# A change to a kernel

A Trainium2 kernel in raw Bass. Each change is traced through the code before it is run; then its result is given, and at the end why.

## The inputs

From the reference program:

~~~python
D_MODEL = 1024
BATCH = 1
SEQ = 256
DEPTH = 2
D_FF = 2816
NORM_EPS = 1e-6
LRU_WIDTH = 512
LRU_HEADS = 8
LRU_HEAD_DIM = LRU_WIDTH // LRU_HEADS
LRU_CONV_WIDTH = 4
LRU_C = 8.0
MLA_HEADS = 8
QK_NOPE_DIM = 64
QK_ROPE_DIM = 32
V_HEAD_DIM = 64
Q_LORA_RANK = 384
KV_LORA_RANK = 256
ROPE_THETA = 10000.0
Q_BLOCK = 128
CONV_CH = 512
CONV_WIDTH = 31
N_BRANCH = 3
IN_A = 2 * LRU_WIDTH
IN_B = Q_LORA_RANK + KV_LORA_RANK + QK_ROPE_DIM
IN_C = 2 * CONV_CH
IN_G = N_BRANCH * D_MODEL
D_IN = IN_A + IN_B + IN_C + IN_G
MAX_POS_OFFSET = 4096
HEAD_DIM = 64
FOX_HEADS = 4
NSA_HEADS = 8
NSA_KV_GROUPS = 2
DIL_HEADS = 4
MIX_WIDTH = (FOX_HEADS + NSA_HEADS + DIL_HEADS) * HEAD_DIM
DIL_PATTERNS = ((128, 1), (512, 4), (2048, 16))
ROPE_THETA_2 = 500000.0
ROPE_DIM = HEAD_DIM // 4
CMP_BLOCK = 32
CMP_STRIDE = 16
CMP_HIDDEN = 4 * HEAD_DIM
SEL_BLOCK = 64
SEL_TOPK = 16
NSA_WINDOW = 512
CONV_WIDTH_2 = 3
RMS_EPS = 1e-6
NEG_INF = -1e30
FORCE_SCORE = 1e9
N_IN = sum(IN_SPLITS)
def setup_inputs(seed=0):
    out = dict(first_inputs(seed))
    for name, value in second_inputs(seed + 1).items():
        if name != "x":
            out[name + "_2"] = value
    return out
def setup_inputs(seed=0):
    import zlib
    import numpy as np
    out = dict(_drawn_inputs(seed))
    spreads = {}
    factors = {'ffn1_norm': 3.328,
     'lru_b_gate': 32.303,
     'q_norm': 8.0,
     'kv_norm': 5.043,
     'conv_ln_g': 2.842,
     'ffn2_norm': 3.959,
     'b_nsa_gate_2': 8.0,
     'cmp_pos_k_2': 4.987,
     'conv_b_2': 4.937,
     'conv_ln_b': 5.925,
     'conv_b_out': 3.657}
    for name, (base, spread) in spreads.items():
        noise = np.random.default_rng([zlib.crc32(name.encode()), seed]).standard_normal(out[name].shape)
        drawn = base * np.exp(spread * noise) if base else spread * noise
        out[name] = __import__('jax').numpy.asarray(drawn.astype(out[name].dtype))
    for name, factor in factors.items():
        out[name] = (out[name] * factor).astype(out[name].dtype)
    return out
~~~

## The kernel

This version passes the check below. Parts that the changes do not touch are left out, as marked.

~~~python
import concourse.bass as bass
from concourse import mybir
from contextlib import ExitStack
import numpy as np
F32 = mybir.dt.float32
F32R = mybir.dt.float32r
I32 = mybir.dt.int32
ACT = mybir.ActivationFunctionType
ALU = mybir.AluOpType
AX = mybir.AxisListType
T = 256
P = 128
D = 1024
KT = D // P
DEPTH = 2
FF = 2816
FT = FF // P
# ... lines 18 to 21 left out
AHEAD = 3
EPS = 1e-6
# ... lines 24 to 40 left out
QKV_HEADS, NOPE, ROPE, VD = 8, 64, 32, 64
MLA_SCALE = (NOPE + ROPE) ** -0.5
CONV_TAPS, LRU_TAPS = 31, 4
def columns(fields):
    at, out = 0, {}
    for name, n in fields:
        out[name] = at
        at += n
    return out, at
# ... lines 50 to 68 stand in the diff
            s.append(("stat_mu", 0))
        if u == LN_AFTER:
            s.append(("stat_ln", 0))
    return s + [("C", t) for t in range(8)] + [("O", i) for i in range(5)]
# ... lines 73 to 80 stand in the diff
class Groups:
    def __init__(self, steps, freer=FREER, fixed=FIXED_BANK):
        self.mark, self.bank, self.freer = {}, {}, {}
        marks = 0
        self.freed_until, main, last, self.before = {"a": 0, "v": 0}, 0, {}, {}
        for kind, i in steps:
# ... lines 87 to 108 left out
        self.marks, self.last = marks, last
class Signal:
    def __init__(self, sem, per, ahead=0):
        self.sem, self.per, self.ahead = sem, per, ahead
# ... lines 113 to 120 left out
    last = {("lr", 0): ("li", 1), ("uq", 0): ("uq", 1), ("uq", 2): ("uq", 3), ("uk", 0): ("uv", 1)}
# ... lines 122 to 126 left out
FOX_HEADS, NSA_HEADS, DIL_HEADS, HD = 4, 8, 4, 64
GROUPS = 2
ATTN_SCALE = HD ** -0.5
CMP_BLOCK, CMP_STRIDE = 32, 16
N_CMP = (T - CMP_BLOCK) // CMP_STRIDE + 1
SLOT = 16
DIL_PATTERNS = ((128, 1), (512, 4), (2048, 16))
ROPE2_HALF = 8
# ... lines 135 to 179 left out
    out += [mark["up0", j] for j in range(FT)]
    return out + [mark["down0", t] - 1 + half for t in range(KT) for half in range(2)]
# ... lines 182 to 188 stand in the diff
        def sbuf(name, shape, dt=F32, stack=ctx):
            return stack.enter_context(nc.sbuf_tensor(name, shape, dt))
# ... lines 191 to 196 left out
        const = sbuf("const", [P, NCONST])
        vec = sbuf("vec", [P, NVEC])
        scr = sbuf("scr", [P, KT, T])
        sq = sbuf("sq", [P, 2, T])
# ... lines 201 to 206 stand in the diff
        eps_col = const[:, CONST["eps"]:CONST["eps"] + 1]
        tiny_col = const[:, CONST["tiny"]:CONST["tiny"] + 1]
        with ExitStack() as phase:
            hid_hi = sbuf("hid_hi", [P, FT, T], F32R, phase)
            hid_lo = sbuf("hid_lo", [P, FT, T], F32R, phase)
            silu = sbuf("silu", [P, 2, T], F32, phase)
            hid = sbuf("hid", [P, 2, T], F32, phase)
# ... lines 214 to 250 left out
        lat_acc = q1[:, 6:8].rearrange("p a t -> p (a t)")
        ratio = pad_r[:, :, LRU_TAPS - 1:]
# ... lines 253 to 260 stand in the diff
            h1 = sbuf("h1", [P, 4, 2 * SLOT], F32, phase)
            h_rep = sbuf("h_rep", [P, 2, 4, 2 * SLOT], F32, phase)
# ... lines 263 to 281 left out
        banks = [ctx.enter_context(nc.psum_tensor(f"bank{b}", [P, 512], F32)) for b in range(8)]
        def col(name, n=0, at=VEC1, rows=slice(0, P)):
            return vec[rows, at[name] + n:at[name] + n + 1]
        def signal(name, per=0, ahead=0):
            return Signal(ctx.enter_context(nc.semaphore(name)), per, ahead)
# ... lines 287 to 292 left out
        class Work:
# ... lines 294 to 298 left out
            def out(self, group):
                return banks[self.g.bank[group]]
            def done(self, layer, group, more=0):
                return self.done_sem(layer, self.g.mark[group] + more)
            def bank_free(self, layer, group):
                before = self.g.before[group]
                wrapped = before is None
                before = before or self.g.last[self.g.bank[group]]
                who, n = self.g.freer[before]
                s = self.freed[who]
                return s(layer, n - s.per) if wrapped else s(layer, n)
            def wait_banks_free(self, pe, layer, groups, taken=()):
# ... lines 311 to 319 left out
                for who, n in latest.items():
                    pe.wait_ge(*self.freed[who](layer, n))
            def freed_sem(self, group):
                return self.freed[self.g.freer[group][0]].sem
# ... lines 324 to 327 left out
        first = Stream("1", UNITS1, used_marks1(work1.g.mark))
        consts_in = signal("consts_in")
# ... lines 330 to 337 stand in the diff
                self.sq_ready = signal(f"sq_ready_{tag}", norms * KT)
                self.sq_summed = signal(f"sq_summed_{tag}", norms * KT, ahead=1)
# ... lines 340 to 347 left out
        vec_full = signal("vec_full", 16)
        vec_free = signal("vec_free", 2, ahead=1)
# ... lines 350 to 386 left out
        o_hi_ready = signal("o_hi_ready", 4)
        work2 = Work("2", layer_steps2(), FREER2, FIXED_BANK2)
        second = Stream("2", UNITS2, used_marks2(work2.g.mark))
# ... lines 390 to 396 stand in the diff
        x_new = signal("x_new", 2 * KT)
        rotated = signal("rotated", 6)
# ... lines 399 to 419 left out
        hid2_made = signal("hid2_made", FT)
        silu2_ready = signal("silu2_ready", FT)
        hid2_hi_ready = signal("hid2_hi_ready", FT)
        hid2_ready = signal("hid2_ready", FT)
        def load_unit(sp, st, l, s, src, more=0):
# ... lines 425 to 427 left out
        def split_hi(act, st, work, l, s, more=0, half=0, floor=0):
            n, before = st.units[s] * P, s - SPLIT_SLOTS
            act.wait_ge(*st.raw_full[s % RAW_SLOTS](l, half * 16 + 16 * (s // RAW_SLOTS + 1)))
            if before >= 0 or floor:
                act.wait_ge(*work.done_sem(l, more + max(st.used[before] if before >= 0 else 0, floor)))
            else:
                act.wait_ge(*work.done_sem(l, st.used[before] - work.g.marks))
            act.activation(w_hi[:, s % SPLIT_SLOTS, 0:n], raw[:, s % RAW_SLOTS, 0:n], ACT.Copy).then_inc(st.hi_ready.sem, 1)
        def split_lo(dve, st, l, s, more=0):
            n = st.units[s] * P
            dve.wait_ge(*st.hi_ready(l, more + (s + 1)))
            dve.tensor_tensor(w_lo[:, s % SPLIT_SLOTS, 0:n], raw[:, s % RAW_SLOTS, 0:n],
                              w_hi[:, s % SPLIT_SLOTS, 0:n].bitcast(F32), ALU.subtract).then_inc(st.lo_ready.sem, 1)
        class Splitter:
            def __init__(self, one, units):
                self.one, self.next, self.units = one, 0, units
            def until(self, s):
                while self.next <= min(s, self.units - 1):
                    self.one(self.next)
                    self.next += 1
# ... lines 448 to 453 left out
        def first_products(pe, nm, l, m, outs):
            for k in range(KT):
                pe.wait_ge(*nm.h_hi_ready(l, KT * m + k + 1))
# ... lines 457 to 460 left out
            for k in range(KT):
                pe.wait_ge(*nm.h_ready(l, KT * m + k + 1))
# ... lines 463 to 471 left out
        def norm_pe(pe, work, nm, l, n):
            pe.wait_ge(*nm.sq_summed(l, KT * n + KT))
            pe.wait_ge(*work.bank_free(l, ("stat", n)))
            out = work.out(("stat", n))[:, 0:T]
# ... lines 476 to 481 stand in the diff
            act.activation(std[:], work.out(("stat", n))[:, 0:T], ACT.Ln, scale=1.0 / D, bias=eps_col)
            act.drain().then_inc(work.freed_sem(("stat", n)), 1)
            act.activation(std[:], std[:], ACT.Exp, scale=-0.5).then_inc(nm.std_ready.sem, 1)
        def norm_act_split(act, nm, l, m):
            for t in range(KT):
                act.wait_ge(*nm.normed(l, KT * m + t + 1))
                act.activation(h_hi[:, t], scr[:, t], ACT.Copy).then_inc(nm.h_hi_ready.sem, 1)
        def norm_dve(dve, nm, l, n, m, gains):
            dve.wait_ge(*nm.std_ready(l, n + 1))
            for t in range(KT):
                dve.scalar_tensor_tensor(scr[:, t], x[:, t], gains(t), std[:], ALU.mult, ALU.mult).then_inc(nm.normed.sem, 1)
            for t in range(KT):
                dve.wait_ge(*nm.h_hi_ready(l, KT * m + t + 1))
                dve.tensor_tensor(h_lo[:, t], scr[:, t], h_hi[:, t].bitcast(F32), ALU.subtract).then_inc(nm.h_ready.sem, 1)
        def square(act, nm, l, k, src, parity):
            act.wait_ge(*nm.sq_summed(l, k - 2))
            act.activation(sq[:, parity], src, ACT.Square).then_inc(nm.sq_ready.sem, 1)
        def sum_squares(pool, nm, l, first_k):
            pool.drain()
            pool.wait_ge(*nm.sq_ready(l, first_k + 1))
            pool.tensor_tensor(acc[:], sq[:, 0], sq[:, 1], ALU.add).then_inc(nm.sq_summed.sem, 2)
            for t in range(2, KT - 1):
                pool.drain()
                pool.wait_ge(*nm.sq_ready(l, first_k + t))
                pool.tensor_tensor(acc[:], acc[:], sq[:, t % 2], ALU.add).then_inc(nm.sq_summed.sem, 2 if t == KT - 2 else 1)
# ... lines 507 to 543 left out
        def ffn_act(act, l, w, at, n, split):
            up, down, st, work = f"up{w}", f"down{w}", first, work1
            def gated(j, more, parity, split_next):
                bank = banks[j % 4]
                act.wait_ge(*work.done(l, (up, 0), more + j))
                act.activation(silu[:, parity], bank[:, 0:T], ACT.Silu).then_inc(silu_ready.sem, 1)
                split_next()
                act.wait_ge(*work.taken(l, (up, 0), more + j))
                act.activation(hid_hi[:, more + j], hid[:, parity], ACT.Copy).then_inc(hid_hi_ready.sem, 1)
            floor = work.g.mark[up, 0] - 1
# ... lines 554 to 573 left out
        def ffn_dve(dve, l, w, at, n, split):
            up, down, st, work = f"up{w}", f"down{w}", first, work1
            def gated(j, more, parity, split_next):
                bank = banks[j % 4]
                dve.wait_ge(*silu_ready(l, more + (w * FT + j + 1)))
                dve.tensor_tensor(hid[:, parity], silu[:, parity], bank[:, T:2 * T], ALU.mult).then_inc(work.freed["v"].sem, 1)
                split_next()
                dve.wait_ge(*hid_hi_ready(l, more + (w * FT + j + 1)))
                dve.tensor_tensor(hid_lo[:, more + j], hid[:, parity], hid_hi[:, more + j].bitcast(F32),
                                  ALU.subtract).then_inc(hid_ready.sem, 1)
# ... lines 584 to 619 left out
        def values_pe(pe, out, v, probs_t, parity, start=True):
# ... lines 621 to 638 left out
        def softmax_dve_sums(dve, row, parity, ready, signal_, gates=None):
            dve.wait_ge(*ready)
            inv = row[:, 8 * parity + 4:8 * parity + 6]
# ... lines 642 to 646 left out
        def softmax_act_norm(act, probs, row, parity, ready, signal_):
            act.wait_ge(*ready)
            act.activation(probs[:, parity, 0:P], probs[:, parity, 0:P], ACT.Identity,
                           scale=row[:, 8 * parity + 4:8 * parity + 5])
            act.activation(probs[:, parity, P:384], probs[:, parity, P:384], ACT.Identity,
                           scale=row[:, 8 * parity + 5:8 * parity + 6]).then_inc(signal_.sem, 1)
# ... lines 653 to 753 left out
        def mixer1_act(act, l, split):
            st, work = first, work1
            for kind, i in EVAC1:
# ... lines 757 to 765 left out
                if kind == "pb":
                    act.wait_ge(*work.done(l, g))
                    for half in range(2):
                        t, src = 2 * i + half, out[:, half * T:half * T + T]
# ... lines 770 to 858 left out
                elif kind == "stat_ln":
# ... lines 860 to 869 left out
                    act.activation(cv_hi[:], conv[:], ACT.Copy).then_inc(cv_hi_ready.sem, 1)
# ... lines 871 to 877 left out
        def log1p_series(dve, e, out, s, s2):
# ... lines 879 to 887 left out
            for n in (13, 11, 9, 7, 5, 3, 1):
# ... lines 889 to 891 left out
                dve.tensor_scalar(out, out, 1.0 / n, None, ALU.add)
            dve.drain()
            dve.tensor_tensor(out, out, s, ALU.mult)
# ... lines 895 to 907 stand in the diff
                        else:
                            last = dve.scalar_tensor_tensor(conv[:, t], glu[:, t, j:j + T], w, conv[:, t], ALU.mult, ALU.add)
                        if j == CONV_TAPS - 1 and t == 3:
# ... lines 911 to 915 left out
            def convolve(n):
                for _ in range(n):
                    next(tap, None)
            for kind, i in EVAC1:
# ... lines 920 to 951 left out
                elif g == ("li", 1):
                    dve.wait_ge(*decay_ready(l, 1))
                    dve.tensor_tensor(r_g[:], ratio, r_g[:], ALU.subtract).then_inc(ratio_ready.sem, 1)
# ... lines 955 to 964 left out
                elif kind == "stat_lat":
# ... lines 966 to 972 left out
                    dve.tensor_tensor(lat_lo[:], lat[:], lat_hi[:].bitcast(F32), ALU.subtract).then_inc(lat_split.sem, 1)
                    dve.wait_ge(*ya_hi_ready(l, 1))
                    dve.tensor_tensor(ya_lo[:], xa[:], ya_hi[:].bitcast(F32), ALU.subtract).then_inc(ya_split.sem, 1)
                elif kind == "pc":
                    dve.wait_ge(*sig_ready(l, i + 1))
                    dve.scalar_tensor_tensor(glu[:, i, CONV_TAPS - 1:], out[:, 0:T], col("b_pc", i), gate[:, i % 2],
                                             ALU.add, ALU.mult).then_inc(work.freed_sem(g), 1)
# ... lines 980 to 985 stand in the diff
                    dve.wait_ge(*q_nope_ready(l, i + 1))
# ... lines 987 to 992 left out
                    dve.tensor_tensor(q1[64:96, 2 * i:2 * i + 2], a, b, ALU.add).then_inc(q_ready.sem, 1)
# ... lines 994 to 1002 left out
                elif kind == "V":
                    dve.wait_ge(*o_hi_ready(l, i + 1))
                    dve.tensor_tensor(o1_lo[:, i], out[:, 0:T], o1_hi[:, i].bitcast(F32), ALU.subtract).then_inc(work.freed_sem(g), 1)
# ... lines 1006 to 1053 left out
        def c2(name, n=0, rows=slice(0, P), width=1):
            return const2[rows, CONST2[name] + n:CONST2[name] + n + width]
        def v2(name, n=0, rows=slice(0, P), width=1):
            return vec[rows, bass.ds(n + VEC2[name], width)]
# ... lines 1058 to 1173 left out
        def mixer2_act(act, l, split):
            st, work = second, work2
            for kind, i in STEPS2:
# ... lines 1177 to 1204 left out
                elif kind == "vb":
                    act.activation(v2b[:, i], out[:, 0:VB_COLS], ACT.Copy).then_inc(work.freed_sem(g), 1)
# ... lines 1207 to 1211 left out
                elif kind == "c2":
                    act.activation(v_cmp[:], out[:, P:P + HD], ACT.Copy)
                    act.activation(k_cmp[0:64, 0:SLOT], out[0:64, 0:SLOT], ACT.Copy)
                    act.activation(k_cmp[64:P, SLOT:2 * SLOT], out[64:P, 0:SLOT], ACT.Copy).then_inc(work.freed_sem(g), 1)
                    act.wait_ge(*forget_abs(l, 1))
                    act.activation(decay[:, 2], decay[:, 1], ACT.Exp, scale=-1.0).then_inc(forget_exp.sem, 1)
# ... lines 1218 to 1220 left out
                elif kind == "TC":
                    act.activation(p_cmp_t[:], out[:, 0:T], ACT.Copy).then_inc(work.freed_sem(g), 1)
# ... lines 1223 to 1225 left out
                elif kind == "T":
                    if i >= 2:
                        act.wait_ge(*work.done(l, ("W" if i - 2 in LAST_OF_TILE else "V", i - 2)))
                    act.activation(probs_t2[:, i % 2, :], out[:, 0:384], ACT.Copy).then_inc(work.freed_sem(g), 1)
                elif kind == "W":
                    act.activation(o2_hi[:, tile_of(i)], out[:, 0:T], ACT.Copy).then_inc(o2_hi_ready.sem, 1)
                elif kind == "O":
# ... lines 1233 to 1239 stand in the diff
            dve.memset(k_cmp[:], 0.0)
            dve.memset(win[:], 0.0).then_inc(win_cleared.sem, 1)
            for kind, i in STEPS2:
# ... lines 1243 to 1246 left out
                if kind == "R":
# ... lines 1248 to 1254 left out
                    dve.tensor_tensor(rot, out[:, 0:width].rearrange("p (a t) -> p a t", t=T), wide(sin2), ALU.mult).then_inc(work.freed_sem(g), 1)
                    dve.tensor_tensor(part, part, wide(cos2), ALU.mult)
                    dve.drain()
                    dve.tensor_tensor(part, part, rot, ALU.add).then_inc(rotated.sem, 1)
                    if i == 1:
# ... lines 1260 to 1265 left out
                        dve.tensor_tensor(win_lo[:], win[:], win_hi[:].bitcast(F32), ALU.subtract).then_inc(win_split.sem, 1)
# ... lines 1267 to 1291 left out
                elif kind == "SC":
# ... lines 1293 to 1295 left out
                    src = out[:, 0:2 * NSA_HEADS * SLOT].rearrange("p (h n) -> p h n", n=SLOT)
# ... lines 1297 to 1306 left out
                        dve.tensor_tensor(per_q(p_cmp, q), per_q(p_cmp, q), mask("cmp_keep", q), ALU.mult)
# ... lines 1308 to 1335 left out
                elif kind == "W":
                    n = TILE_DONE.index(i)
# ... lines 1338 to 1350 stand in the diff
                act.wait_ge(*x_new(l, KT * m + t + 1))
                square(act, n2, l, KT * (n + 1) + t + 1, x[:, t], t % 2)
        def ffn2_act(act, l, split):
            up, down, st, work, at = "up0", "down0", second, work2, FFN2_AT
# ... lines 1355 to 1382 stand in the diff
                        split_hi(act, st, work, l, base + 2 * g + e, it * 4, it * 2)
                    output(g, it * 2)
            split.next = base + 12
            split.until(base + 2 * 7)
            output(6, 0)
            output(7, 0)
# ... lines 1389 to 1396 stand in the diff
                        part = into[:, parity, back:T]
                        last = dve.scalar_tensor_tensor(part, out[:, half * T:half * T + T - back], wcol(more + j, half, 2 - back),
                                                        part, ALU.mult, ALU.add)
                    if back == 1:
# ... lines 1401 to 1417 stand in the diff
                    split_lo(dve, st, l, base + u, it * 4)
            split.next = base + 12
            split.until(len(st.units) - 1)
        MAGIC = 1.5 * 2 ** 23
        def rotary_dve(dve, table, pos, whole, freq, phase, done):
            dve.tensor_scalar(table, pos, freq, None, ALU.mult)
            dve.drain()
            dve.tensor_scalar(whole, table, phase, 1.0 / TWO_PI, ALU.add, ALU.mult)
            dve.drain()
            dve.tensor_scalar(whole, whole, MAGIC, None, ALU.add)
            dve.drain()
            dve.tensor_scalar(whole, whole, -MAGIC, None, ALU.add)
            for part in (6.28125, 0.0019350051879882812, 3.019915981956753e-07):
                dve.drain()
                dve.scalar_tensor_tensor(table, whole, -part, table, ALU.mult, ALU.add)
            dve.drain()
            dve.tensor_scalar(table, table, phase, 3.1415925, ALU.add, ALU.min)
# ... lines 1435 to 1442 stand in the diff
        def stream(w, units, at, l, count=1):
            start = sum(units[:at]) * BLOCK
            n = units[at] * BLOCK
            view = w[l, start:start + n * count].rearrange("(u p n) -> u p n", p=P, n=units[at] * P)
            return view
# ... lines 1448 to 1456 stand in the diff
                for at in (0, FFN1_AT):
                    if at:
                        for s in range(MIX1_AT, FFN1_AT):
                            load_unit(sp, first, l, s, stream(io["w1"], UNITS1, s, l)[0])
                    load_loop(sp, first, l, stream(io["w1"], UNITS1, at, l, FT), at, FT, 16)
# ... lines 1462 to 1468 stand in the diff
                sp.wait_ge(*vec2_free(l, 0))
                sp.dma_start(vec[:, 0:NVEC2], io["vec2"][l]).then_inc(vec2_full.sem, 16)
                for s in range(FFN2_AT):
                    load_unit(sp, second, l, s, stream(io["w2"], UNITS2, s, l)[0])
                load_loop(sp, second, l, stream(io["w2"], UNITS2, FFN2_AT, l, FT), FFN2_AT, FT, 16)
                load_loop(sp, second, l, stream(io["w2"], UNITS2, FFN2_AT + FT, l, 2 * KT), FFN2_AT + FT, 2 * KT, HALF)
            for t in range(0, KT, 2):
                sp.wait_ge(*x_new(DEPTH - 1, KT + t + 2))
                sp.dma_start(xv(io["out"])[:, t:t + 2], x[:, t:t + 2]).then_inc(out_done.sem, 16)
# ... lines 1478 to 1484 stand in the diff
                norm_pe(pe, work1, n1, l, 1)
                mixer1_pe(pe, l)
                norm_pe(pe, work1, n1, l, 2)
# ... lines 1488 to 1513 stand in the diff
                ffn_act(act, l, 0, 0, 0, split)
                norm_act_root(act, work1, n1, l, 1)
# ... lines 1516 to 1537 stand in the diff
                post_norm_act(act, l, 1, 0)
                norm_act_root(act, work2, n2, l, 2)
# ... lines 1540 to 1547 stand in the diff
                return lambda s: split_lo(dve, first, l, s)
# ... lines 1549 to 1594 stand in the diff
            with pool.Fori(0, DEPTH) as l:
                sum_squares(pool, n1, l, KT + 1)
# ... lines 1597 to 1605 stand in the diff
    return w.reshape(k // P, P, c).transpose(1, 0, 2).reshape(P, -1)
def unit(*parts):
    return np.concatenate(parts, axis=1).ravel()
# ... lines 1609 to 1620 left out
def mixer1_units(i, l):
    w = i["w_in"][l]
    pa, pb, pc, pg = np.split(w, [1024, 1696, 2720], axis=1)
    key = np.concatenate([np.zeros((D, 64), w.dtype), pe_swapped(pb[:, 640:672])], axis=1)
    lat = np.concatenate([pb[:, 0:640], key], axis=1)
    uq = i["w_uq"][l].reshape(384, QKV_HEADS, NOPE + ROPE)
    uq = np.concatenate([uq[..., :NOPE], pe_swapped(uq[..., NOPE:])], axis=-1)
    ukv = i["w_ukv"][l].reshape(256, QKV_HEADS, NOPE + VD)
    uk = np.ascontiguousarray(ukv[..., :NOPE]).reshape(256, -1)
    uv = np.ascontiguousarray(ukv[..., NOPE:]).reshape(256, -1)
# ... lines 1631 to 1639 left out
    for kind, n in UNIT_ORDER1:
# ... lines 1641 to 1652 left out
        elif kind in branches:
# ... lines 1654 to 1661 left out
    return np.stack([np.concatenate(units) for units in layers])
# ... lines 1663 to 1680 left out
def causal_bias():
    q, k = np.arange(P)[:, None], np.arange(P)[None, :]
    tri = np.where(k <= q, 0.0, MASKED)
    return np.concatenate([tri, np.zeros((P, P)), tri], axis=1)
def const_of(i):
    freq, phase = np.zeros((P, 1)), np.zeros((P, 1))
# ... lines 1687 to 1694 stand in the diff
def mixer2_units(i, l):
    names = ("fq", "fk", "fv", "ff", "nq", "kc", "vc", "ks", "vs", "kw", "vw", "ng", "dq", "dk", "dv")
# ... lines 1697 to 1707 left out
    for kind, n in UNIT_ORDER2:
        if kind == "f":
            out.append(tiles_of(tiles, F_TILES[n]))
        elif kind in ("va", "vb"):
# ... lines 1712 to 1719 left out
def vec2_of(i, l):
    pos = lambda a: a.reshape(16, 2 * HD).T
    by = dict(norm0=cols(i["attn_pre_norm_2"][l]), norm1=cols(i["attn_post_norm_2"][l]), norm2=cols(i["ffn_pre_norm_2"][l]),
              norm3=cols(i["ffn_post_norm_2"][l]),
# ... lines 1724 to 1730 left out
def const2_of():
# ... lines 1732 to 1744 left out
    n = np.arange(SLOT)
    keep = np.stack([(n[None] < N_CMP) & (n[None] * CMP_STRIDE + CMP_BLOCK - 1 <= (p + P * half)[:, None]) for half in range(2)], axis=1)
# ... lines 1747 to 1758 stand in the diff
    from concourse.bass_utils import run_bass_kernel_spmd as run
    i = {name: np.asarray(a) for name, a in i.items()}
# ... lines 1761 to 1773 left out
    io = {n: nc.dram_tensor("in_" + n, a.shape, mybir.dt.from_np(a.dtype), kind="ExternalInput").ap() for n, a in arrays.items()}
    io["out"] = nc.dram_tensor("out", (P, KT * T), F32, kind="ExternalOutput").ap()
# ... lines 1776 to 1779 left out
~~~

## The check

Each version is built for the chip and then run in the instruction-level simulator with its race detector on. The run must end, and the outputs must be finite and agree with the reference within bounds. A version can fail by a data race, a semaphore race, a deadlock, NaN or inf, wrong values, a read of memory that it has not written, or a refusal by the build. The simulator fills memory that was never written with NaN and refuses most reads of bytes that still belong to an earlier tile.

## Change 1, to the kernel above

~~~diff
--- before.py
+++ after.py
@@ -50,19 +50,22 @@
 VEC1, NVEC1 = columns([("norm0", 8), ("norm1", 8), ("norm2", 8), ("b_pb", 6), ("b_pc", 8), ("b_pa", 8), ("b_gate", 24),
                        ("lru_w", 16), ("lru_b", 4), ("lru_br", 4), ("lru_bi", 4), ("lam", 4), ("q_norm", 3),
                        ("kv_norm", 2), ("dw_w", 4 * CONV_TAPS), ("dw_b", 4), ("ln_g", 4), ("ln_b", 4), ("b_pw", 8)])
-CONST, NCONST = columns([("ones", P), ("ident", P), ("causal", 384), ("freq1", 1), ("phase1", 1), ("eps", 1), ("tiny", 1), ("final", 8)])
+CONST, NCONST = columns([("ones", P), ("ident", P), ("causal", 384), ("freq1", 1), ("phase1", 1), ("eps", 1), ("tiny", 1), ("final", 8),
+                         ("freq_c", 1), ("freq_s", 1), ("phase_c", 1), ("phase_s", 1)])
 def first_steps():
     s = [("pa", i) for i in range(4)] + [("pb", 0), ("pb", 1)]
     s += [("lr", 0), ("lr", 1), ("li", 0), ("li", 1)]
-    s += [("pb", 2), ("pc", 0), ("stat_lat", 0), ("pc", 1), ("pc", 2), ("pc", 3)]
+    s += [("pb", 2), ("pc", 0), ("pc", 1), ("stat_lat", 0), ("pc", 2), ("pc", 3)]
     s += [("uq", i) for i in range(4)] + [("uk", 0), ("uk", 1), ("uv", 0), ("uv", 1)]
     s += [("S", 0), ("S", 1)]
     for u in range(8):
-        s += [("A", u), ("T", u)]
-        if u % 2:
-            s.append(("V", u // 2))
+        s.append(("A", u))
+        if u and u % 2 == 0:
+            s.append(("V", u // 2 - 1))
+        s.append(("T", u))
         if u + 2 < QKV_HEADS:
             s.append(("S", u + 2))
+    s.append(("V", 3))
     for u in range(8):
         s.append(("B", u))
         if u == MU_AFTER:
@@ -73,8 +76,8 @@
 MU_AFTER, LN_AFTER = 4, 6
 STEPS1 = first_steps()
 EVAC1 = list(STEPS1)
-EVAC1.remove(("pc", 0))
-EVAC1.insert(EVAC1.index(("stat_lat", 0)) + 1, ("pc", 0))
+EVAC1.remove(("stat_lat", 0))
+EVAC1.insert(EVAC1.index(("pc", 0)), ("stat_lat", 0))
 FREER = dict(pb="a", pc="v", pa="a", stat_lat="a", uq="v", uk="a", uv="a", lr="a", li="a", S="v", T="a", V="v",
              A="v", C="a", B="v", O="v", stat_mu="v", stat_ln="a", stat="a", up="v", down="v")
 FIXED_BANK = dict(stat_lat=7, stat_mu=7, stat_ln=7, stat=7, T=6, V=7)
@@ -182,7 +185,7 @@
 VEC2, NVEC2 = columns([("norm0", 8), ("norm1", 8), ("norm2", 8), ("norm3", 8), ("b_forget", 1), ("b_nsa", 24),
                        ("pos_k", 16), ("pos_v", 16), ("w2k", 128), ("w2v", 128), ("conv_w", 3 * 2 * FT), ("conv_b", 2 * FT)])
 CONST2, NCONST2 = columns([("perm", P), ("dil", 384), ("pick", FOX_HEADS * P), ("cmp_bias", 2 * SLOT), ("cmp_keep", 2 * SLOT),
-                           ("own", NSA_HEADS), ("freq_c", 1), ("freq_s", 1), ("phase_c", 1), ("phase_s", 1)])
+                           ("own", NSA_HEADS)])
 NVEC = max(NVEC1, NVEC2)
 def build(nc, io):
     with ExitStack() as ctx:
@@ -201,6 +204,8 @@
         acc = sbuf("acc", [P, T])
         std = sbuf("std", [P, T])
         trig1 = sbuf("trig1", [P, T])
+        cos2 = sbuf("cos2", [P, T])
+        sin2 = sbuf("sin2", [P, T])
         ones = const[:, CONST["ones"]:CONST["ones"] + P]
         ident = const[:, CONST["ident"]:CONST["ident"] + P]
         causal = const[:, CONST["causal"]:CONST["causal"] + 384]
@@ -253,8 +258,6 @@
         with ExitStack() as phase:
             sbuf("spacer", [P, 52 * 256], F32, phase)
             const2 = sbuf("const2", [P, NCONST2], F32, phase)
-            cos2 = sbuf("cos2", [P, T], F32, phase)
-            sin2 = sbuf("sin2", [P, T], F32, phase)
             v2a = sbuf("v2a", [P, 2, 512], F32, phase)
             v2b = sbuf("v2b", [P, 2, VB_COLS], F32, phase)
             gates2 = sbuf("gates2", [P, 2, 24], F32, phase)
@@ -330,8 +333,7 @@
         x_in = signal("x_in")
         credited = signal("credited")
         out_done = signal("out_done")
-        setup_v = signal("setup_v")
-        setup_p = signal("setup_p")
+        turned = signal("turned")
         trig_ready = signal("trig_ready")
         class Norms:
             def __init__(self, tag, norms, made):
@@ -390,7 +392,6 @@
         n2 = Norms("2", 4, 2)
         x_final = signal("x_final")
         consts2_in = signal("consts2_in")
-        turned = signal("turned")
         trig2_ready = signal("trig2_ready")
         vec2_full = signal("vec2_full", 16)
         vec2_free = signal("vec2_free", 2, ahead=1)
@@ -476,6 +477,14 @@
             pe.matmul(out, ones, acc[:], start=True, stop=False)
             pe.wait_ge(*nm.sq_ready(l, KT * n + KT))
             pe.matmul(out, ones, sq[:, (KT - 1) % 2], start=False, stop=True).then_inc(work.done_sem.sem, 1)
+        def norm_pe_direct(pe, work, nm, l, n):
+            pe.wait_ge(*work.bank_free(l, ("stat", n)))
+            for t in range(KT):
+                pe.wait_ge(*nm.sq_ready(l, KT * n + t + 1))
+                last = pe.matmul(work.out(("stat", n))[:, 0:T], ones, sq[:, t % 2], start=t == 0, stop=t == KT - 1)
+                if t < KT - 1:
+                    last.then_inc(nm.sq_summed.sem, 2 if t == KT - 2 else 1)
+            last.then_inc(work.done_sem.sem, 1)
         def norm_act_root(act, work, nm, l, n):
             act.preload_act_table_set(LOG_EXP)
             act.wait_ge(*work.done(l, ("stat", n)))
@@ -895,13 +904,13 @@
             dve.drain()
             dve.tensor_scalar(out, out, 2.0, None, ALU.mult)
             dve.drain()
-        TAPS_AT = dict(uq=4, uk=5, uv=5, S=2, A=3, B=8)
+        TAPS_AT = dict(pc=7, uq=3, uk=4, uv=4, S=2, A=4, B=9)
         def mixer1_dve(dve, l, split):
             st, work = first, work1
             def taps():
-                for j in range(CONV_TAPS):
+                for pair, j in ((pair, j) for pair in range(2) for j in range(CONV_TAPS)):
                     dve.drain()
-                    for t in range(4):
+                    for t in range(2 * pair, 2 * pair + 2):
                         w = col("dw_w", CONV_TAPS * t + j)
                         if j == 0:
                             last = dve.tensor_scalar(conv[:, t], glu[:, t, 0:T], w, col("dw_b", t), ALU.mult, ALU.add)
@@ -980,6 +989,9 @@
                     if i == 1:
                         dve.tensor_tensor(rope_t[64:96, 0, 0:T], key_pe[64:96], trig1[64:96], ALU.mult)
                         dve.tensor_tensor(rope_t[64:96, 1, 0:T], key_pe[96:128], trig1[96:128], ALU.mult).then_inc(key_terms.sem, 1)
+                        convolve(TAPS_AT[kind])
+                    if i > 1:
+                        convolve(TAPS_AT[kind])
                 elif kind == "uq":
                     if i == 0:
                         dve.wait_ge(*key_rope_ready(l, 1))
@@ -1233,7 +1245,7 @@
                     for half, t in enumerate(O2_UNITS[i]):
                         src = out[:, half * T:half * T + T]
                         square(act, n2, l, KT + t + 1, src, t % 2)
-                        last = act.activation(scr[:, t], src, ACT.Copy)
+                        last = act.activation(scr[:, t], src, ACT.Identity, scale=v2("norm1", t))
                     last.then_inc(work.freed_sem(g), 1)
         def mixer2_dve(dve, l, split):
             st, work = second, work2
@@ -1338,13 +1350,15 @@
                     dve.wait_ge(*o2_hi_ready(l, n + 1))
                     dve.tensor_tensor(o2_lo[:, tile_of(i)], out[:, 0:T], o2_hi[:, tile_of(i)].bitcast(F32),
                                       ALU.subtract).then_inc(work.freed_sem(g), 1)
-        def post_norm_dve(dve, l, n, m, gains):
+        def post_norm_dve(dve, l, n, m):
             dve.wait_ge(*n2.std_ready(l, n + 1))
-            for t in range(KT):
-                dve.scalar_tensor_tensor(scr[:, t], scr[:, t], gains(t), std[:], ALU.mult, ALU.mult)
-            dve.drain()
-            for t in range(KT):
-                dve.tensor_tensor(x[:, t], x[:, t], scr[:, t], ALU.add).then_inc(x_new.sem, 1)
+            pair = lambda ap, t: ap[:, t:t + 2]
+            for t in range(0, KT + 2, 2):
+                if t < KT:
+                    dve.tensor_tensor(pair(scr, t), pair(scr, t), std[:].unsqueeze(1).to_broadcast([P, 2, T]), ALU.mult)
+                if t:
+                    dve.tensor_tensor(pair(x, t - 2), pair(x, t - 2), pair(scr, t - 2), ALU.add).then_inc(x_new.sem, 2)
+                dve.drain()
         def post_norm_act(act, l, n, m):
             norm_act_root(act, work2, n2, l, n)
             for t in range(KT):
@@ -1355,28 +1369,35 @@
             floor = work.g.mark[up, 0] - 1
             wcol = lambda j, half, tap: v2("conv_w", j + tap * 2 * FT + half * FT)
             bcol = lambda j, half: v2("conv_b", j + half * FT)
-            def gated(j, more, parity, split_next):
-                out = banks[j % 4]
+            def high_part(j, more):
+                act.wait_ge(*hid2_made(l, more + (j + 1)))
+                act.activation(hid_hi[:, more + j], hid[:, j % 2], ACT.Copy).then_inc(hid2_hi_ready.sem, 1)
+            def gated(j, more, split_next):
+                out, parity = banks[j % 4], j % 2
                 act.wait_ge(*work.done(l, (up, 0), more + j))
                 act.activation(silu[:, parity], out[:, 0:T], ACT.Identity, scale=wcol(more + j, 0, 2), bias=bcol(more + j, 0))
                 act.activation(conv2[:, parity], out[:, T:2 * T], ACT.Identity, scale=wcol(more + j, 1, 2),
                                bias=bcol(more + j, 1)).then_inc(last_tap_ready.sem, 1)
                 split_next()
+                if j:
+                    high_part(j - 1, more)
                 act.wait_ge(*work.taken(l, (up, 0), more + j))
                 act.activation(silu[:, parity], silu[:, parity], ACT.Silu).then_inc(silu2_ready.sem, 1)
-                act.wait_ge(*hid2_made(l, more + (j + 1)))
-                act.activation(hid_hi[:, more + j], hid[:, parity], ACT.Copy).then_inc(hid2_hi_ready.sem, 1)
+            for j in range(2):
+                gated(j, 0, lambda: split.until(at + j + AHEAD))
             with act.Fori(0, 4) as it:
-                for u in range(4):
-                    gated(u, it * 4, u % 2, lambda: split_hi(act, st, work, l, at + u + AHEAD, it * 4, it * 2, floor))
-            split.next = at + 16 + AHEAD
-            for j in range(16, FT):
-                gated(j, 0, j % 2, lambda: split.until(at + j + AHEAD))
+                for u in range(2, 6):
+                    gated(u, it * 4, lambda: split_hi(act, st, work, l, at + u + AHEAD, it * 4, it * 2, floor))
+            split.next = at + 18 + AHEAD
+            for j in range(18, FT):
+                gated(j, 0, lambda: split.until(at + j + AHEAD))
+            high_part(FT - 1, 0)
             base = at + FT + AHEAD
             def output(t, more):
                 act.wait_ge(*work.done(l, (down, 0), more * 2 + 2 * t))
                 square(act, n2, l, more + (KT * 3 + t + 1), banks[2 + t % 2][:, 0:T], t % 2)
-                act.activation(scr[:, more + t], banks[2 + t % 2][:, 0:T], ACT.Copy).then_inc(work.freed["a"].sem, 1)
+                act.activation(scr[:, more + t], banks[2 + t % 2][:, 0:T], ACT.Identity,
+                               scale=v2("norm3", more + t)).then_inc(work.freed["a"].sem, 1)
             with act.Fori(0, 3) as it:
                 for g in range(2):
                     for e in range(2):
@@ -1389,8 +1410,12 @@
         def ffn2_dve(dve, l, split):
             up, st, work, at = "up0", second, work2, FFN2_AT
             wcol = lambda j, half, tap: v2("conv_w", j + tap * 2 * FT + half * FT)
-            def gated(j, more, parity, split_next):
-                out = banks[j % 4]
+            def low_part(j, more):
+                dve.wait_ge(*hid2_hi_ready(l, more + (j + 1)))
+                dve.tensor_tensor(hid_lo[:, more + j], hid[:, j % 2], hid_hi[:, more + j].bitcast(F32),
+                                  ALU.subtract).then_inc(hid2_ready.sem, 1)
+            def gated(j, more, split_next):
+                out, parity = banks[j % 4], j % 2
                 dve.wait_ge(*last_tap_ready(l, more + (j + 1)))
                 for back in (1, 2):
                     for half, into in enumerate((silu, conv2)):
@@ -1401,17 +1426,19 @@
                         dve.drain()
                 last.then_inc(work.freed["v"].sem, 1)
                 split_next()
+                if j:
+                    low_part(j - 1, more)
                 dve.wait_ge(*silu2_ready(l, more + (j + 1)))
                 dve.tensor_tensor(hid[:, parity], silu[:, parity], conv2[:, parity], ALU.mult).then_inc(hid2_made.sem, 1)
-                dve.wait_ge(*hid2_hi_ready(l, more + (j + 1)))
-                dve.tensor_tensor(hid_lo[:, more + j], hid[:, parity], hid_hi[:, more + j].bitcast(F32),
-                                  ALU.subtract).then_inc(hid2_ready.sem, 1)
+            for j in range(2):
+                gated(j, 0, lambda: split.until(at + j + AHEAD))
             with dve.Fori(0, 4) as it:
-                for u in range(4):
-                    gated(u, it * 4, u % 2, lambda: split_lo(dve, st, l, at + u + AHEAD, it * 4))
-            split.next = at + 16 + AHEAD
-            for j in range(16, FT):
-                gated(j, 0, j % 2, lambda: split.until(at + j + AHEAD))
+                for u in range(2, 6):
+                    gated(u, it * 4, lambda: split_lo(dve, st, l, at + u + AHEAD, it * 4))
+            split.next = at + 18 + AHEAD
+            for j in range(18, FT):
+                gated(j, 0, lambda: split.until(at + j + AHEAD))
+            low_part(FT - 1, 0)
             base = at + FT + AHEAD
             with dve.Fori(0, 3) as it:
                 for u in range(4):
@@ -1435,8 +1462,8 @@
             dve.drain()
             dve.tensor_scalar(table, table, -3.1415925, None, ALU.max).then_inc(done.sem, 1)
         pos_i = scr[:, 0].bitcast(I32)
-        freq1 = const[:, CONST["freq1"]:CONST["freq1"] + 1]
-        phase1 = const[:, CONST["phase1"]:CONST["phase1"] + 1]
+        pos2_i = scr[:, 3].bitcast(I32)
+        c1 = lambda name: const[:, CONST[name]:CONST[name] + 1]
         final_gain = lambda t: const[:, CONST["final"] + t:CONST["final"] + t + 1]
         xv = lambda ap: ap.rearrange("p (k t) -> p k t", k=KT)
         w1_rows = io["w1"].shape[1]
@@ -1448,9 +1475,10 @@
         block = ctx.enter_context(nc.Block())
         @block.sync
         def _(sp):
+            sp.dma_start(x[:], xv(io["x"])).then_inc(x_in.sem, 16)
             sp.dma_start(const[:], io["const"]).then_inc(consts_in.sem, 16)
-            sp.dma_start(x[:], xv(io["x"])).then_inc(x_in.sem, 16)
-            sp.dma_start(pos_i, io["pos1"].to_broadcast([P, T])).then_inc(x_in.sem, 16)
+            sp.dma_start(pos_i, io["pos1"].to_broadcast([P, T])).then_inc(consts_in.sem, 16)
+            sp.dma_start(pos2_i, io["pos2"].to_broadcast([P, T])).then_inc(consts_in.sem, 16)
             with sp.Fori(0, DEPTH) as l:
                 sp.wait_ge(*vec_free(l, 0))
                 sp.dma_start(vec[:, 0:NVEC1], io["vec1"][l]).then_inc(vec_full.sem, 16)
@@ -1462,7 +1490,6 @@
                     load_loop(sp, first, l, stream(io["w1"], UNITS1, at + FT, l, 2 * KT), at + FT, 2 * KT, HALF)
             sp.wait_ge(*x_final(0, KT))
             sp.dma_start(const2[:], io["const2"]).then_inc(consts2_in.sem, 16)
-            sp.dma_start(pos_i, io["pos2"].to_broadcast([P, T])).then_inc(consts2_in.sem, 16)
             sp.wait_ge(*vec_free(DEPTH, 0))
             sp.wait_ge(*first.lo_ready(DEPTH - 1, len(UNITS1)))
             with sp.Fori(0, DEPTH) as l:
@@ -1478,7 +1505,7 @@
             sp.wait_ge(out_done.sem, 16 * KT // 2)
         @block.tensor
         def _(pe):
-            pe.wait_ge(consts_in.sem, 16)
+            pe.wait_ge(consts_in.sem, 48)
             with pe.Fori(0, DEPTH) as l:
                 norm_pe(pe, work1, n1, l, 0)
                 ffn_pe(pe, first, work1, n1, l, 0, 0, 0, hid_ready)
@@ -1488,26 +1515,27 @@
                 ffn_pe(pe, first, work1, n1, l, 1, FFN1_AT, 2, hid_ready)
             norm_pe(pe, work1, n1, DEPTH, 0)
             with pe.Fori(0, DEPTH) as l:
-                norm_pe(pe, work2, n2, l, 0)
+                norm_pe_direct(pe, work2, n2, l, 0)
                 mixer2_pe(pe, l)
                 norm_pe(pe, work2, n2, l, 1)
-                norm_pe(pe, work2, n2, l, 2)
+                norm_pe_direct(pe, work2, n2, l, 2)
                 ffn_pe(pe, second, work2, n2, l, 0, FFN2_AT, 1, hid2_ready)
                 norm_pe(pe, work2, n2, l, 3)
         @block.scalar
         def _(act):
             def one(l):
                 return lambda s: split_hi(act, first, work1, l, s)
-            act.wait_ge(setup_v.sem, 1)
-            act.activation(trig1[:], trig1[:], ACT.Sin).then_inc(trig_ready.sem, 1)
-            act.wait_ge(x_in.sem, 32)
+            act.wait_ge(x_in.sem, 16)
             for t in range(KT):
                 square(act, n1, 0, t + 1, x[:, t], t % 2)
+            act.wait_ge(consts_in.sem, 48)
+            act.wait_ge(*turned(0, 1))
+            act.activation(trig1[:], trig1[:], ACT.Sin).then_inc(trig_ready.sem, 1)
             with act.Fori(0, DEPTH) as l:
-                act.wait_ge(*vec_full(l, 16))
                 split = Splitter(one(l), len(UNITS1))
                 split.until(0)
                 norm_act_root(act, work1, n1, l, 0)
+                act.wait_ge(*vec_full(l, 16))
                 norm_act_split(act, n1, l, 0)
                 split.until(AHEAD - 1)
                 act.preload_act_table_set(SILU)
@@ -1516,22 +1544,22 @@
                 norm_act_split(act, n1, l, 1)
                 mixer1_act(act, l, split)
                 norm_act_root(act, work1, n1, l, 2)
+                act.drain().then_inc(vec_free.sem, 1)
                 norm_act_split(act, n1, l, 2)
                 act.preload_act_table_set(SILU)
                 ffn_act(act, l, 1, FFN1_AT, 2, split)
-                act.drain().then_inc(vec_free.sem, 1)
             norm_act_root(act, work1, n1, DEPTH, 0)
             for t in range(KT):
                 act.wait_ge(*x_final(0, t + 1))
                 square(act, n2, 0, t + 1, x[:, t], t % 2)
-            act.wait_ge(*turned(0, 2))
+            act.wait_ge(*turned(0, 3))
             act.activation(cos2[:], cos2[:], ACT.Sin)
             act.activation(sin2[:], sin2[:], ACT.Sin).then_inc(trig2_ready.sem, 1)
             with act.Fori(0, DEPTH) as l:
-                act.wait_ge(*vec2_full(l, 16))
                 split = Splitter(lambda s: split_hi(act, second, work2, l, s), len(UNITS2))
                 split.until(0)
                 norm_act_root(act, work2, n2, l, 0)
+                act.wait_ge(*vec2_full(l, 16))
                 norm_act_split(act, n2, l, 0)
                 split.until(AHEAD - 1)
                 mixer2_act(act, l, split)
@@ -1540,8 +1568,8 @@
                 norm_act_split(act, n2, l, 1)
                 act.preload_act_table_set(SILU)
                 ffn2_act(act, l, split)
+                act.drain().then_inc(vec2_free.sem, 1)
                 post_norm_act(act, l, 3, 1)
-                act.drain().then_inc(vec2_free.sem, 1)
         @block.vector
         def _(dve):
             def one(l):
@@ -1549,46 +1577,44 @@
             for s in (first.lo_ready, work1.done_sem, work1.freed["v"], work1.freed["a"], n1.sq_summed, vec_free,
                       second.lo_ready, work2.done_sem, work2.freed["v"], work2.freed["a"], n2.sq_summed, vec2_free):
                 dve.sem_inc(s.sem, s.per)
-            dve.wait_ge(consts_in.sem, 16)
-            dve.wait_ge(x_in.sem, 32)
+            dve.wait_ge(consts_in.sem, 48)
             dve.tensor_copy(scr[:, 1], pos_i)
+            dve.tensor_copy(scr[:, 4], pos2_i)
             dve.drain()
-            rotary_dve(dve, trig1[:], scr[:, 1], scr[:, 2], freq1, phase1, setup_v)
+            rotary_dve(dve, trig1[:], scr[:, 1], scr[:, 2], c1("freq1"), c1("phase1"), turned)
+            rotary_dve(dve, cos2[:], scr[:, 4], scr[:, 5], c1("freq_c"), c1("phase_c"), turned)
+            rotary_dve(dve, sin2[:], scr[:, 4], scr[:, 6], c1("freq_s"), c1("phase_s"), turned)
+            dve.wait_ge(*trig_ready(0, 1))
+            dve.wait_ge(x_in.sem, 16)
             with dve.Fori(0, DEPTH) as l:
-                dve.wait_ge(*vec_full(l, 16))
                 split = Splitter(one(l), len(UNITS1))
                 split.until(0)
+                dve.wait_ge(*vec_full(l, 16))
                 norm_dve(dve, n1, l, 0, 0, lambda t: col("norm0", t))
                 split.until(AHEAD - 1)
                 ffn_dve(dve, l, 0, 0, 0, split)
                 norm_dve(dve, n1, l, 1, 1, lambda t: col("norm1", t))
                 mixer1_dve(dve, l, split)
                 norm_dve(dve, n1, l, 2, 2, lambda t: col("norm2", t))
+                dve.drain().then_inc(vec_free.sem, 1)
                 ffn_dve(dve, l, 1, FFN1_AT, 2, split)
-                dve.drain().then_inc(vec_free.sem, 1)
             dve.wait_ge(*n1.std_ready(DEPTH, 1))
             for t in range(KT):
                 dve.scalar_tensor_tensor(x[:, t], x[:, t], final_gain(t), std[:], ALU.mult, ALU.mult).then_inc(x_final.sem, 1)
-            dve.wait_ge(consts2_in.sem, 32)
-            dve.drain()
-            dve.tensor_copy(scr[:, 1], pos_i)
-            dve.drain()
-            rotary_dve(dve, cos2[:], scr[:, 1], scr[:, 2], c2("freq_c"), c2("phase_c"), turned)
-            dve.drain()
-            rotary_dve(dve, sin2[:], scr[:, 1], scr[:, 2], c2("freq_s"), c2("phase_s"), turned)
             dve.wait_ge(*trig2_ready(0, 1))
+            dve.wait_ge(consts2_in.sem, 16)
             with dve.Fori(0, DEPTH) as l:
-                dve.wait_ge(*vec2_full(l, 16))
                 split = Splitter(lambda s: split_lo(dve, second, l, s), len(UNITS2))
                 split.until(0)
+                dve.wait_ge(*vec2_full(l, 16))
                 norm_dve(dve, n2, l, 0, 0, lambda t: v2("norm0", t))
                 split.until(AHEAD - 1)
                 mixer2_dve(dve, l, split)
-                post_norm_dve(dve, l, 1, 0, lambda t: v2("norm1", t))
+                post_norm_dve(dve, l, 1, 0)
                 norm_dve(dve, n2, l, 2, 1, lambda t: v2("norm2", t))
                 ffn2_dve(dve, l, split)
-                post_norm_dve(dve, l, 3, 1, lambda t: v2("norm3", t))
                 dve.drain().then_inc(vec2_free.sem, 1)
+                post_norm_dve(dve, l, 3, 1)
         @block.gpsimd
         def _(pool):
             sum_squares(pool, n1, 0, 1)
@@ -1597,9 +1623,8 @@
                 mixer1_pool(pool, l)
                 sum_squares(pool, n1, l, 2 * KT + 1)
                 sum_squares(pool, n1, l, 3 * KT + 1)
-            sum_squares(pool, n2, 0, 1)
             with pool.Fori(0, DEPTH) as l:
-                for n in range(1, 5):
+                for n in (1, 3):
                     sum_squares(pool, n2, l, KT * n + 1)
 def tile_blocks(w, rows=None):
     k, c = w.shape
@@ -1687,8 +1712,13 @@
     inv = 10000.0 ** (-np.arange(0, ROPE, 2, dtype=np.float64) / ROPE)
     freq[64:128, 0] = np.concatenate([inv, inv, -inv, inv])
     phase[64:96] = np.pi / 2
+    inv2 = 500000.0 ** (-2.0 * np.arange(ROPE2_HALF) / (2 * ROPE2_HALF))
+    d = np.arange(P) % HD
+    freq2 = np.where(d < 2 * ROPE2_HALF, inv2[d % ROPE2_HALF], 0.0)
     parts = dict(ones=np.ones((P, P)), ident=np.eye(P), causal=causal_bias(), freq1=freq, phase1=phase,
-                 eps=np.full((P, 1), EPS), tiny=np.full((P, 1), 1e-30))
+                 eps=np.full((P, 1), EPS), tiny=np.full((P, 1), 1e-30),
+                 freq_c=freq2[:, None], freq_s=np.where(d < ROPE2_HALF, -freq2, freq2)[:, None],
+                 phase_c=np.full((P, 1), np.pi / 2), phase_s=np.zeros((P, 1)))
     parts = {k: v.astype(np.float32) for k, v in parts.items()}
     parts["final"] = cols(i["final_norm"])
     return np.concatenate([parts[k] for k in CONST], axis=1)
@@ -1747,12 +1777,8 @@
     own = np.zeros((P, NSA_HEADS))
     for head in range(NSA_HEADS):
         own[SLOT * head:SLOT * head + SLOT, head] = 1
-    inv = 500000.0 ** (-2.0 * np.arange(ROPE2_HALF) / (2 * ROPE2_HALF))
-    d = p % HD
-    freq = np.where(d < 2 * ROPE2_HALF, inv[d % ROPE2_HALF], 0.0)
     parts = dict(perm=perm, dil=dil, pick=pick.reshape(P, -1), cmp_bias=np.where(keep, 0.0, MASKED).reshape(P, -1),
-                 cmp_keep=keep.reshape(P, -1), own=own, freq_c=freq[:, None], freq_s=np.where(d < ROPE2_HALF, -freq, freq)[:, None],
-                 phase_c=np.full((P, 1), np.pi / 2), phase_s=np.zeros((P, 1)))
+                 cmp_keep=keep.reshape(P, -1), own=own)
     return np.concatenate([parts[name].astype(np.float32) for name in CONST2], axis=1)
 def kernel(**i):
     import concourse.bacc as bacc
~~~

### Trace

1. Hunks in order.
 - CONST gains four columns, CONST2 loses them.
 - STEPS1/EVAC1: `stat_lat` and `pc` trade places, and `V` moves behind the next `A`.
 - `cos2`/`sin2` leave the phase stack.
 - `setup_v`/`setup_p` become `turned`.
 - New `norm_pe_direct` sums squares on TensorE and increments `sq_summed`.
 - `TAPS_AT` and `taps` are reordered by pairs of `conv` tiles.
 - Gains `norm1`/`norm3` move to the ScalarE evacuation into `scr`, and `post_norm_dve` runs in pairs with `x_new` += 2.
 - `ffn2_act`/`ffn2_dve` delay the high and low parts by one unit, with loops over 2..5.
 - Setup DMAs, `consts_in` 48, `scr` slots 0 and 3 for positions.
 - `vec_free`/`vec2_free` are signalled earlier.
 - PE uses the direct norm for n2 norms 0 and 2; Pool drops the sum before its second loop and runs only n = 1 and 3.
 - The frequency tables move on the host.

2. Setup. Three DMAs each add 16 to `consts_in`, and every waiter asks for 48, the full total, so no partial completion can satisfy it. DVE copies `scr[:,0]` to 1 and `scr[:,3]` to 4, drains, and the three `rotary_dve` calls use `scr` 2, 5 and 6 as scratch, giving `turned` 1, 2, 3. ScalarE applies Sin to `trig1` after `turned` 1, and to `cos2`/`sin2` after 3. The sin and cos columns are in `const`, which has landed. DVE waits `trig_ready` and x before the loop. This closes.

3. ScalarE squares x after `x_in` 16 without the constants. Pool consumes them; the credit `dve.sem_inc(s.sem, s.per)` comes before DVE's first wait, so nothing circles at the start.

4. Placement. `cos2` and `sin2` add 2 KiB outside the phase stack. In the second phase `const2` still follows the spacer and later buffers move down by about the same 2 KiB. The total cannot be formed from the printed lines.

5. ffn2 with the delay. Could ScalarE at j overwrite `silu[:, j%2]` before the product j-2 reads it? In gated(j-1) it ran `high_part(j-2)`, which waits `hid2_made` >= j-1, so product j-2 is complete. DVE writes `hid[:, j%2]` at j after `low_part(j-1)`, which waits `hid2_hi_ready` >= j; the ScalarE read of j-2 came earlier. Loop trips: it=0 covers j 2..5, it=3 covers 14..17, then 18..21, then the part for 21. Banks j%4 repeat with a step of 4. No cycle: ScalarE's high part j-1 needs product j-1, which needs only `silu2_ready` j, already issued.

6. `post_norm_dve`: t=0 multiplies pair 0 and drains; t=2 multiplies pair 2 and adds pair 0; t=8 adds pair 6. Each add reads a product from before a drain. `x_new` grows by 2 four times, 8 in all per call, and the two calls of a layer give its `2 * KT`.

7. `vec2_free` before the last post-norm: `norm3` is now read in `output` on ScalarE, before its drain, and DVE's gains come earlier too. `vec_free` before ffn 1: the printed ffn bodies read no `vec`; lines 554 to 573 are left out.

8. Taps. 62 pair steps exist if each yields once (lines 911 to 915 left out). By `pc` 1..3 at most 21 are taken, all on `glu` tiles 0 and 1, with a drain leading each step. Pair 1 begins past step 31, after `pc` 3. Closes.

9. `norm_pe_direct` counts: matmuls t=0..5 add 1 each, t=6 adds 2, t=7 adds none: 8. Square t (k=t+1) waits for k-2 = t-1, reached by matmul t-2, the reader of that parity. Per norm this balances as Pool's 2+1+1+1+1+2 does.

10. Besides DVE's credit at setup, two engines now increment n2's `sq_summed`. Are their increments ordered? Pool's norm 1 sum waits `sq_ready` 10, squares issued by ScalarE after it waited on PE's norm 0 completion. PE's norm 2 starts after `norm_pe` waited `sq_summed` 16. The phases alternate in order.

11. Who consumes every square that ScalarE issues on n2? `post_norm_act(act, l, 3, 1)` stands in `act.Fori(0, DEPTH)`, so it also runs for l=1, with `square(act, n2, l, KT * (n + 1) + t + 1, ...)`: k = 33..40. Each first waits `nm.sq_summed(l, k - 2)`, that is 31..38.

12. The totals for n2: per = `norms * KT` = 32, ahead=1, credit 32. The body of `Signal` is left out, but `vec_free(DEPTH, 0)` against a credit of 2 and 2 per layer fits threshold = (l+ahead)*per+n. Layer 0: PE norm 0 gives 8, Pool n=1 gives 8, PE norm 2 gives 8, Pool n=3 gives 8: 64 with the credit. Squares k=33..40 of layer 0 are read by PE's `norm_pe_direct(..., l=1, 0)`, so they proceed. Layer 1 adds 32: 96.

13. Layer 1's last squares: k=33 asks 64+31=95, passes. k=34 asks 96, passes. k=35 asks 97. Who brings the 97th? Before the change Pool's `range(1, 5)` included n=4, which summed k=33..39 in every layer, the last one too. Now `for n in (1, 3)` omits it, and its replacement is the PE norm 0 of the following layer. PE's loop ends at l=1 with `norm_pe(pe, work2, n2, l, 3)`, and no `norm_pe_direct` for `DEPTH` follows. Pool has ended too, and DVE increments `sq_summed` only at setup.

14. Could the threshold be met some other way? The SP output only waits for `x_new`, so the result may be stored, but ScalarE remains on 97 with 96 reached. The stop does not depend on timing.

15. Weighing: the walked data accesses are ordered, the ffn2 delay and the paired adds among them. The certain fault is ScalarE's wait at the third square of the last post-norm in layer 1, with no incrementer left. The forecast is a run that never ends.

Verdict before the run: it deadlocks (chance of passing: 4 in 100).

### Result

The version deadlocked.

~~~text
DeadlockException: Deadlock detected!
simulate(): machine quiescent with 6 timeline(s) still parked — deadlock:
  The program has branches, so an instruction said to be still to come may never run.
  Core 0: ACT is stuck at I-9340 (Activation, kernel.py:507): sq_summed_2 (Sem170) is 96 and must be >= 97. Everything found on this core that adds to it has run; DVE I-9380 (EventSemaphore, just before kernel.py:1581) is the last in program order.
  Core 0: PL is stuck at I-12289 (EventSemaphore): barrier_Pool_Activation_PE_DVE_SP_gather (Sem96) is 3 and must be >= 4. ACT I-12280 (Drain) would add 1, but comes 14 instructions after I-9340, where ACT is stuck.
  Core 0: SP is stuck at I-12287 (EventSemaphore, just after kernel.py:1504): barrier_Pool_Activation_PE_DVE_SP_release (Sem97) is 0 and must be >= 1. PL I-12290 (EventSemaphore) would add 4, but comes 1 instruction after I-12289, where PL is stuck.
  Core 0: DVE is stuck at I-12285 (EventSemaphore): barrier_Pool_Activation_PE_DVE_SP_release (Sem97) is 0 and must be >= 1. PL I-12290 (EventSemaphore) would add 4, but comes 1 instruction after I-12289, where PL is stuck.
  Core 0: PE is stuck at I-12283 (EventSemaphore): barrier_Pool_Activation_PE_DVE_SP_release (Sem97) is 0 and must be >= 1. PL I-12290 (EventSemaphore) would add 4, but comes 1 instruction after I-12289, where PL is stuck.
~~~

## Trying a fix

Step 13 found this fault. The message matches it: ACT is stuck with `sq_summed_2` at 96 and needs 97. The final squares need a consumer, so `norm_pe_direct` has to follow PE's loop with layer `DEPTH`, as `norm_pe` already does for `n1`.

~~~diff
--- before.py
+++ after.py
@@ -1522,4 +1522,5 @@
                 ffn_pe(pe, second, work2, n2, l, 0, FFN2_AT, 1, hid2_ready)
                 norm_pe(pe, work2, n2, l, 3)
+            norm_pe_direct(pe, work2, n2, DEPTH, 0)
         @block.scalar
         def _(act):
~~~

The added matmuls wait for `sq_ready` 65 to 72, exactly the last eight squares, and bring `sq_summed` from 96 to 104, while ScalarE needs at most 102. The bank wait counts a release already made after norm 3. One surplus `done_sem` increment has no later waiter, and the PSUM result is never read. The handover repeats that of layer 0. What remains is a race or value error that the deadlock hid, which looks unlikely. Chance of passing: 90 in 100.

The patched version passed the check.

The pass confirms that the fault is gone, and the check found no data or semaphore race behind it; the patched version was not run on a chip. The patch cures it and keeps the change whole, at the price of eight matmuls whose result nobody reads. "has to follow PE's loop" is too strong: `sum_squares(pool, n2, DEPTH, 1)` after Pool's loop looks able to serve. The forecast's bank wait guessed at left-out lines of `Groups`.

## Why change 1 failed

A wait beyond the sum of all increments never ends, whatever the timing. The rule comes from the code and the message. Before the change Pool's `range(1, 5)` protected these lines: its n=4 summed the squares for the next norm 0, all but the eighth, in the same trip that issued them, the last trip included. A chip would hang on the failing version too (not run).

The trace in hindsight. The forecast was right, by the right cause: steps 11 to 13 hold. Step 5 is false in "needs only `silu2_ready` j": before product j-1, DVE also waits on `last_tap_ready` j, through `split_lo` on `hi_ready`, and through `low_part(j-2)` on `hid2_hi_ready` j-1; ScalarE issues all three before its high part j-1, so no cycle follows. Step 12 guessed the threshold from the left-out body of `Signal`, and the message agrees with it. Steps 7 and 8 rested on left-out lines, and step 4 left the space total open; the program did build. No second fault was named, and the patched version showed none.

To carry over. When the work that consumes a loop-carried product moves from the end of one trip to the head of the next, check whether the last trip's producer waits for that consumer; if it does, leave it a consumer, or move the producer along or drop it from the last trip. Sum the semaphore's increments against its last wait.
